# A change to a kernel

A Trainium2 kernel in raw Bass. Each change is traced through the code before it is run; then its result is given, and at the end why.

## The inputs

From the reference program:

~~~python
D_MODEL = 1024
BATCH = 1
SEQ = 256
DEPTH = 2
GRID_W = 64
CTX_LEN = 256
N_MIXERS = 3
EXPAND = 2
E_WIDTH = EXPAND * D_MODEL
HEAD_DIM = 128
N_Q_HEADS = E_WIDTH // HEAD_DIM
N_KV_HEADS = max(1, N_Q_HEADS // 4)
Q_PER_KV = N_Q_HEADS // N_KV_HEADS
KV_WIDTH = N_KV_HEADS * HEAD_DIM
WINDOW = 128
ATTN_BLOCK = 128
ROPE_THETA = 10000.0
S5_GROUP = 16
S5_GROUPS = E_WIDTH // S5_GROUP
S5_STATE = 64
S5_CHUNK = 128
HG_HEAD_DIM = 128
HG_HEADS = E_WIDTH // HG_HEAD_DIM
HG_CHUNK = 64
ATTN_IN = 2 * E_WIDTH + 2 * KV_WIDTH
S5_IN = 2 * E_WIDTH
HG_IN = 5 * E_WIDTH
NORM_EPS = 1e-5
NEG_INF = -1e30
A_GROUPS = 8
A_GROUP_DIM = 64
A_WIDTH = A_GROUPS * A_GROUP_DIM
A_CHUNK = 128
B_HEADS = 8
B_HEAD_DIM = 64
B_WIDTH = B_HEADS * B_HEAD_DIM
B_BRANCHES = ((128, 1), (512, 4), (2048, 16))
B_BLOCK = 128
C_HEADS = 4
C_DK = 128
C_DV = 256
C_GATE_RANK = 16
C_TAU = 16.0
C_CHUNK = 64
D_FF = 2816
CONV_W = 3
EPS = 1e-6
NEG = -1e30
N_EVEN = (DEPTH + 1) // 2
N_ODD = DEPTH // 2
def setup_inputs(seed=0):
    out = dict(first_inputs(seed))
    for name, value in second_inputs(seed + 1).items():
        if name != "x":
            out[name + "_2"] = value
    return out
def setup_inputs(seed=0):
    import zlib
    import numpy as np
    out = dict(_drawn_inputs(seed))
    spreads = {}
    factors = {'ctx': 8.0,
     'c_ctx': 4.273,
     'ada_b': 8.0,
     'attn_sink': 8.0,
     's5_w_in': 3.814,
     's5_lam_re': 64.0,
     's5_lam_im': 64.0,
     's5_log_step': 64.0,
     's5_b_re': 64.0,
     's5_b_im': 64.0,
     's5_c_re': 64.0,
     's5_c_im': 64.0,
     's5_d': 4.176,
     's5_glu_w': 8.0,
     's5_glu_b': 8.0,
     'ev_a_ln_g_2': 3.061,
     'ev_a_ln_b_2': 8.0,
     'ev_q_g_2': 7.619,
     'ev_k_g_2': 7.746,
     'ffn_conv_b_2': 6.837}
    for name, (base, spread) in spreads.items():
        noise = np.random.default_rng([zlib.crc32(name.encode()), seed]).standard_normal(out[name].shape)
        drawn = base * np.exp(spread * noise) if base else spread * noise
        out[name] = jnp.asarray(drawn.astype(out[name].dtype))
    for name, factor in factors.items():
        out[name] = (out[name] * factor).astype(out[name].dtype)
    return out
~~~

## The kernel

This version passes the check below. Parts that the changes do not touch are left out, as marked.

~~~python
from contextlib import ExitStack, contextmanager
import numpy as np
import concourse.bass as bass
from concourse import mybir
F32 = mybir.dt.float32
F32R = mybir.dt.float32r
I32 = mybir.dt.int32
ALU = mybir.AluOpType
ACT = mybir.ActivationFunctionType
AX = mybir.AxisListType.X
P = 128
DM = 1024
# ... lines 13 to 30 left out
    def __init__(self, eng, sem, passed=None):
        self.eng, self.sem, self.base, self.k, self.passed = eng, sem, 0, 0, passed
# ... lines 33 to 81 left out
        def sem(s, n):
            s.sems.append(nc.alloc_semaphore(name=f"{name}_{n}"))
            return s.sems[-1]
# ... lines 85 to 108 left out
        for sem, n in free:
# ... lines 110 to 400 left out
def attention_projection(core, hparts, q, kn, v, z, xc):
    nc, d = core.nc, core.d
    with phase(core, "qkvz") as ph:
# ... lines 404 to 408 left out
        mm_done, act_free, dve_free, tables = ph.sem("mm_done"), ph.sem("act_free"), ph.sem("dve_free"), ph.sem("tables")
# ... lines 410 to 415 left out
        with ph.block() as block:
            @block.sync
            def _(sp):
                sp.dma_start(cos[:], d["rope_cos"][:]).then_inc(tables, 16)
                sp.dma_start(sin[:], d["rope_sin"][:]).then_inc(tables, 16)
# ... lines 421 to 460 left out
            def _(dve):
# ... lines 462 to 466 left out
                dve.wait_ge(tables, 32)
# ... lines 468 to 824 left out
SG = 16
SN = E // SG
# ... lines 827 to 831 left out
CG = P // SG
LEVELS = 5
LAGW = (2 * CH - 1) * SG
# ... lines 835 to 842 left out
def s5_tables(core, ph):
    nc, d = core.nc, core.d
    names = "lr li er ei k ea r absr co si den nr sr si2 t1 t2".split()
    T = {n: ph.sb("tab_" + n, [P, P]) for n in names}
    V = lambda n: T[n][:]
# ... lines 848 to 855 left out
    bA, bb = ph.sb("bA", [P, 2, SN, SG]), ph.sb("bb", [P, 2, SN, SG])
    bt = ph.sb("bt", [P, 2, SN // 2, SG])
# ... lines 858 to 866 left out
    def on_scalar(act):
# ... lines 868 to 870 left out
        nc.scalar.activation(V("ea"), V("er"), ACT.Exp).then_inc(from_act, 1)
        act.wait_ge(to_act, 2)
        nc.scalar.activation(V("si"), V("r"), ACT.Sin)
        nc.scalar.activation(V("co"), V("absr"), ACT.Sin, scale=-1.0, bias=half_pi[:, 0:1]).then_inc(from_act, 1)
# ... lines 875 to 920 left out
    def on_vector(dve):
# ... lines 922 to 938 left out
        mul(by_step(V("er")), by_step(V("lr")), step)
        dve.sem_inc(to_act, 1)
        mul(by_step(V("ei")), by_step(V("li")), step)
        chain.run(v.tensor_scalar(V("k"), V("ei"), 1.0 / TWO_PI, ROUND, ALU.mult, ALU.add))
        chain.run(v.tensor_scalar(V("k"), V("k"), -ROUND, None, ALU.add))
        chain.run(v.scalar_tensor_tensor(out=V("r"), in0=V("k"), scalar=-TP1, in1=V("ei"), op0=ALU.mult, op1=ALU.add))
        for part in (TP2, TP3):
            chain.run(v.scalar_tensor_tensor(out=V("r"), in0=V("k"), scalar=-part, in1=V("r"), op0=ALU.mult, op1=ALU.add))
        chain.run(v.tensor_scalar(V("r"), V("r"), PI_BELOW, -PI_BELOW, ALU.min, ALU.max))
        chain.run(v.tensor_scalar(V("t1"), V("r"), -1.0, None, ALU.mult))
        add(V("absr"), V("r"), V("t1"), ALU.max)
        dve.sem_inc(to_act, 1)
        mul(V("t1"), V("lr"), V("lr"))
        mul(V("t2"), V("li"), V("li"))
        add(V("den"), V("t1"), V("t2"))
        chain.run(v.reciprocal(V("den"), V("den")))
        dve.wait_ge(from_act, 3)
        re, im = pw[:, 0, 0, :], pw[:, 0, 1, :]
        mul(re, V("co"), V("ea"))
        mul(im, V("si"), V("ea"))
        chain.run(v.tensor_scalar(V("nr"), re, -1.0, None, ALU.add))
        mul(V("t1"), V("nr"), V("lr"))
        mul(V("t2"), im, V("li"))
        add(V("sr"), V("t1"), V("t2"))
        mul(V("sr"), V("sr"), V("den"))
        mul(V("t1"), im, V("lr"))
        mul(V("t2"), V("nr"), V("li"))
        add(V("si2"), V("t1"), V("t2"), ALU.subtract)
        mul(V("si2"), V("si2"), V("den"))
        for n in (1, 2, 4):
            product(pw[:, n:2 * n], pw[:, n - 1, 0, :], pw[:, n - 1, 1, :], pw[:, 0:n], n)
        v.tensor_copy(qw[:, 0, 0, :], V("sr"))
        v.tensor_copy(qw[:, 0, 1, :], V("si2"))
        product(qw[:, 1:CH], V("sr"), V("si2"), pw[:, 0:CH - 1], CH - 1)
# ... lines 973 to 976 left out
    def bbar_on_vector(dve):
# ... lines 978 to 980 left out
        for h in range(2):
            gs = slice(h * half, (h + 1) * half)
            wide = lambda n: scale[:, n, gs].unsqueeze(1).unsqueeze(3).to_broadcast([P, 2, half, SG])
# ... lines 984 to 995 left out
class InputWeights:
    RING = 4
    def __init__(self, core, ph, first, blocks, b, q, t2):
        self.core, self.first, self.blocks, self.b, self.q, self.t2 = core, first, blocks, b, q, t2
        self.b_in, self.q_in, self.out = [[ph.sem(f"wp_{n}{s}") for s in range(self.RING)] for n in ("b_in", "q_in", "out")]
        self.t2_made, self.scaled, self.made = [ph.sem("wp_" + n) for n in ("t2_made", "scaled", "made")]
    def load(self, sp, n):
        d, s = self.core.d, n % self.RING
        if n >= self.RING:
            sp.wait_ge(self.made, 2 * (n - self.RING + 1))
            sp.wait_ge(self.out[s], 16 * (n // self.RING))
        at = (self.first + n) * WB
        q, b = d["s5_q"], d["s5_bT"]
        for c in range(2):
            sp.dma_start(self.q[s][:, c * WB * P:(c + 1) * WB * P],
                         bass.AP(tensor=q.tensor, offset=q.offset + (c * SN + at) * P, ap=[[2 * SN * P, CH], [0, SG], [1, WB * P]])).then_inc(self.q_in[s], 16)
        sp.dma_start(self.b[s], bass.AP(tensor=b.tensor, offset=b.offset + at * 2 * P,
                                        ap=[[0, CH], [SN * 2 * P, SG], [1, WB * 2 * P]])).then_inc(self.b_in[s], 16)
    def begin(self, sp):
        for n in range(self.RING):
            self.load(sp, n)
    def store(self, sp, n):
        s, at = n % self.RING, self.first + n
# ... lines 1019 to 1024 left out
    def last(self, sp):
        for s in range(self.RING):
            sp.wait_ge(self.out[s], 16 * ((self.blocks + self.RING - 1 - s) // self.RING))
    def make(self, pool, n):
        g, s = self.core.nc.gpsimd, n % self.RING
# ... lines 1030 to 1032 left out
        pool.wait_ge(self.q_in[s], 32 * (n // self.RING + 1))
        pool.wait_ge(self.b_in[s], 16 * (n // self.RING + 1))
# ... lines 1035 to 1042 left out
class EarlyQuads:
# ... lines 1044 to 1059 left out
    def turn(self, sp, n):
        for c in range(2):
            sp.wait_ge(self.made, 2 * n + c + 1)
            sp.dma_start(self.core.d["s5_V"][n][:, c], self.v[c][:]).then_inc(self.out[c], 16)
# ... lines 1064 to 1068 left out
    def make(self, pool):
        nc, g, shape = self.core.nc, self.core.nc.gpsimd, [P, 4, CH, SG]
        pool.wait_ge(self.tab_in, 16)
        chain = Chain(pool, self.steps)
        lay = lambda m: m.rearrange("p (g t n) -> p g t n", g=4, t=CH)
        for n in range(self.count):
            k, q = n // 2, n % 2
            if q == 0:
                pool.wait_ge(self.c_in[k % 2], 16 * (k // 2 + 1))
            power = lambda c: self.ptab[:, :, c, 4 * n:4 * n + 4].rearrange("p t g -> p g t").unsqueeze(3).to_broadcast(shape)
            coef = lambda c: self.cc[:, k % 2, c, q * 64:q * 64 + 64].rearrange("p (g n) -> p g n", g=4).unsqueeze(2).to_broadcast(shape)
            for c in range(2):
                if n:
                    pool.wait_ge(self.out[c], 16 * n)
                g.tensor_tensor(lay(self.v[c][:]), power(c), coef(0), ALU.mult)
                chain.run(g.tensor_tensor(lay(self.tmp[:]), power(1 - c), coef(1), ALU.mult))
                g.tensor_tensor(self.v[c][:], self.v[c][:], self.tmp[:], ALU.subtract if c else ALU.add).then_inc(self.made, 1)
                pool.wait_ge(self.made, 2 * n + c + 1)
CPAD = P + SG
class SsmUnits:
    UNITS = 2 * CT
    @staticmethod
    def at(n):
        if 0 <= n < CT:
            return [n]
        n -= CT
        return [CT + 2 * n, CT + 2 * n + 1] if 0 <= n < CT // 2 else []
def s5_unit(core, u):
    return core.ring[:, 0, (u % 4) * KT * P:(u % 4 + 1) * KT * P]
def s5_input_weights(core, s):
    return core.ring[:, 1, s * 2 * KT * P:(s + 1) * 2 * KT * P]
def s5_unit_load(core, sp, u):
    sp.dma_start(s5_unit(core, u), core.d["s5_w"][u]).then_inc(core.s5_unit_landed[u % 4], 16)
def s5_weights_load(core, sp, k):
    sp.dma_start(s5_input_weights(core, k % 2), core.d["s5_W"][k].rearrange("p h x -> p (h x)")).then_inc(core.s5_w_landed[k % 2], 16)
def s5_prefetch(core, sp):
    for u in range(4):
        s5_unit_load(core, sp, u)
    for k in range(2):
        s5_weights_load(core, sp, k)
def gate_region(core, u):
    return core.ring[:, 1 - u % 4 // 2, (u % 2) * ET * P:(u % 2 + 1) * ET * P]
def gate_load(core, sp, u):
    sp.dma_start(gate_region(core, u), core.d["s5_glu_w"][u]).then_inc(core.gate_landed[u % 4], 16)
def s5_mixer(core, hparts, xc, low, wparts, gT):
    nc, d = core.nc, core.d
    BACK, LAG, OUT = 2, 9, 10
    RING = 6
    STEPS = CT + OUT + 1
    lo, hi = slice(0, SS), slice(SS, P)
    with phase(core, "ssm") as ph:
        rest_of_S = ph.sb("rest_of_S", [P, 2 * 2 * NCH * QG - LT * DM])
        w_lead, w_rest = [m[:].rearrange("p (s k c) -> p s k c", s=2, k=KT) for m in wparts]
        gate_lead, gate_rest = [m[:].rearrange("p (k c) -> p k c", k=ET) for m in wparts]
        g_parts = [m[:].rearrange("p k n -> p (k n)").rearrange("p (k n) -> p k n", k=ET) for m in hparts]
        us = ph.sb("us", [P, CH, NCH])
        ub = [ph.sb(f"ub{s}", [P, CG, NCH]) for s in range(3)]
        ul = ph.sb("ul", [P, 9, CG, LC])
        S = nc.alloc_sbuf_tensor_at("ssm_S", [P, 2, 2, NCH, QG], F32, offset=low)
        t2 = ph.sb("t2", [P, 2, LC // 2, QG])
        apow = ph.sb("apow", [P, 2, LEVELS, 3, QG])
        hs = ph.sb("hs", [P, 2, QG, LC])
        V = ph.sb("V", [P, RING, 2, 4, P])
        ptab = ph.sb("ptab", [P, 2, CH, 2, QG])
        b_all, b_fw, b_bw = [ph.sb(n, [P, 2, 2, CPAD]) for n in ("b_all", "b_fw", "b_bw")]
        cc = ph.sb("cc", [P, 4, 2, P])
        cn = ph.sb("cn", [P, 2, P])
        lags = ph.sb("lags", [P, 2, LAGW])
        feed = ph.sb("feed", [P, SN // 4, SG])
        mask = ph.sb("mask", [P, SG])
        gb = ph.sb("gb", [P, 4, NL])
        zb = ph.sb("zb", [P, 2, NL])
        vt = ph.sb("vt", [P, 512])
        T = core.x[:, 0, :].rearrange("p (g m) -> p g m", g=CG)
        yv = core.x[:, 1, :].rearrange("p (t m) -> p t m", t=CH)
        ps_u = ph.ps("ps_u", [P, NTOK])
        t1 = ph.ps("t1", [P, 2, LC // 2, QG])
        ps_s = [ph.ps(f"ps_s{h}", [P, 2, 4, NCH]) for h in range(2)]
        ps_l = ph.ps("ps_l", [P, 2, LAGW])
        ps_y = [ph.ps(f"ps_y{h}", [P, 4, P]) for h in range(2)]
        sem = ph.sem
        lead_made, rest_made, u_done, u_kept, z_done, z_made = [sem(n) for n in "lead_made rest_made u_done u_kept z_done z_made".split()]
        s_done, s_kept, ul_made, scanned, hs_made, steps = [sem(n) for n in "s_done s_kept ul_made scanned hs_made steps".split()]
        l_done, l_kept, cn_made, v_steps, v_made = [sem(n) for n in "l_done l_kept cn_made v_steps v_made".split()]
        y_done, y_kept, turned, g_made, cleared, feed_made = [sem(n) for n in "y_done y_kept turned g_made cleared feed_made".split()]
        u_stored, lag_stored, T_landed, g_stored, z_stored, feed_in = [sem(n) for n in "u_stored lag_stored T_landed g_stored z_stored feed_in".split()]
        ub_landed = [sem(f"ub_landed{s}") for s in range(3)]
        b_landed, tables, apow_in, V_landed = [[sem(f"{n}{s}") for s in range(2)] for n in ("b_landed", "tables", "apow_in", "V_landed")]
        c_landed = [sem(f"c_landed{s}") for s in range(4)]
        MADE = EarlyQuads.FIRST
        spilled, g_in, g_lead_made, g_rest_made, gate_lead_made, gate_rest_made = [sem(n) for n in "spilled g_in g_lead_made g_rest_made gate_lead_made gate_rest_made".split()]
        mod = ModulatedParts(core, ph, 1, xc, hparts, [m[:].rearrange(o) for m, o in ((ps_s[0], "p c g n -> p (c g n)"), (ps_s[1], "p c g n -> p (c g n)"),
                                                                                      (ps_y[0], "p g n -> p (g n)"), (ps_y[1], "p g n -> p (g n)"))],
                             [hs[:].rearrange("p c g s -> p (c g s)")[:, i * NTOK:(i + 1) * NTOK] for i in range(4)])
        units = SsmUnits.at
        is_ct = lambda k: 0 <= k < CT
        lagged = d["lags"]
        def windows(k):
            return bass.AP(tensor=lagged.tensor, offset=lagged.offset + k * SG * CG * LAGW, ap=[[SG, CH], [LAGW, SG * CG], [1, P]])
        with ph.block() as block:
            @block.sync
            def _(sp):
                def small_loads(k):
                    s = k % 2
                    cols = slice(k * P, (k + 1) * P)
                    b = d["s5_bb"].rearrange("p c g m -> p c (g m)")
                    sp.dma_start(b_all[:, s, :, 0:P], b[:, :, cols]).then_inc(b_landed[s], 16)
                    sp.dma_start(b_fw[lo, s, :, 0:P], b[lo, :, cols]).then_inc(b_landed[s], 16)
                    sp.dma_start(b_bw[hi, s, :, 0:P], b[hi, :, cols]).then_inc(b_landed[s], 16)
                def c_load(k):
                    sp.dma_start(cc[:, k % 4], d["s5_cA"][k]).then_inc(c_landed[k % 4], 16)
                def table_load(q):
                    sp.dma_start(ptab[:, q % 2], d["s5_p"][:, q]).then_inc(tables[q % 2], 16)
                def apow_load(q):
                    sp.dma_start(apow[:, q % 2], d["s5_a"][:, q]).then_inc(apow_in[q % 2], 16)
                def quad_load(r):
                    sp.dma_start(V[:, r % RING], d["s5_V"][r - MADE]).then_inc(V_landed[r % 2], 16)
                sp.dma_start(d["x1"], core.x[:]).then_inc(spilled, 16)
                for q in range(2):
                    table_load(q)
                for k in range(4):
                    c_load(k)
                sp.wait_ge(cleared, 3)
                for k in range(2):
                    small_loads(k)
                for q in range(2):
                    apow_load(q)
                sp.dma_start(mask[:], d["mask16"]).then_inc(feed_in, 16)
                for j in range(4):
                    of = d["s5_d"].rearrange("o (r j n) -> o j r n", j=4, n=SG)[:, j]
                    sp.dma_start(feed[32 * j:32 * j + 32], of.to_broadcast([32, SN // 4, SG])).then_inc(feed_in, 16)
                for n in range(STEPS + 1):
                    k, kl = n - OUT, n - LAG
                    for u in units(n):
                        if u + 4 < SsmUnits.UNITS:
                            sp.wait_ge(rest_made, u + 1)
                            s5_unit_load(core, sp, u + 4)
                    if n >= 3 and is_ct(n - 1):
                        sp.wait_ge(s_done, 2 * (n - 2))
                        s5_weights_load(core, sp, n - 1)
                    if n == CT + BACK + 1:
                        sp.wait_ge(s_done, 2 * CT)
                        for u in range(2):
                            gate_load(core, sp, u)
                    if is_ct(n - 1):
                        sp.wait_ge(u_kept, n)
                        to = d["u"][n - 1]
                        sp.dma_start(bass.AP(tensor=to.tensor, offset=to.offset, ap=[[CH * NCH, CG], [CG * CH * NCH, SG], [1, CH * NCH]]), us[:]).then_inc(u_stored, 16)
                    done = units(n - 1)
                    if done and done[0] >= CT:
                        sp.wait_ge(z_made, n - CT)
                        sp.dma_start(d["z"][done[0] - CT:done[-1] - CT + 1].rearrange("u p n -> p u n"), zb[:]).then_inc(z_stored, 16)
                    if k == 11:
                        sp.wait_ge(hs_made, 12)
                        for q in range(2):
                            sp.wait_ge(g_stored, 16 * (q + 1))
                            sp.dma_start(gT[:, 4 * q:4 * q + 4, :], d["g"][4 * q:4 * q + 4].rearrange("j p n -> p j n")).then_inc(g_in, 16)
                    if k in (6, 10):
                        q = (k - 6) // 4
# ... lines 1228 to 1236 stand in the diff
                        if kl + 4 < CT:
                            if kl < MADE // 2:
                                sp.wait_ge(v_made, 4 * (kl + 1))
                            c_load(kl + 4)
                    if n >= BACK + 8 and (n - BACK - 8) % 4 == 0 and (n - BACK) // 4 < NQ:
                        sp.wait_ge(scanned, (n - BACK) // 4 - 1)
                        apow_load((n - BACK) // 4)
                    if is_ct(n - 1):
                        sp.wait_ge(u_stored, 16 * n)
                        if n >= 4:
                            sp.wait_ge(s_done, 2 * (n - 3))
                            sp.wait_ge(ul_made, n - 3)
                        src = d["u"][n - 1]
                        sp.dma_start(ub[(n - 1) % 3][:], bass.AP(tensor=src.tensor, offset=src.offset,
                                                                 ap=[[NCH, CH], [CH * NCH, SG * CG], [1, NCH]])).then_inc(ub_landed[(n - 1) % 3], 16)
                    if kl == 0:
                        sp.wait_ge(spilled, 16)
                        sp.wait_ge(mod.turned, KT)
                    if is_ct(kl):
                        sp.wait_ge(lag_stored, 64 * (kl + 1))
                        sp.wait_ge(y_done, kl)
                        sp.dma_start(T, windows(kl)).then_inc(T_landed, 16)
                    if is_ct(k) and k + 3 < CT and 2 * (k + 3) >= MADE:
                        sp.wait_ge(y_done, k + 1)
                        for r in (2 * k + 6, 2 * k + 7):
                            quad_load(r)
                    if is_ct(k) and k % 4 == 3 and k // 4 + 2 < MADE // 8:
                        sp.wait_ge(v_made, 4 * (k + 1))
                        table_load(k // 4 + 2)
                sp.wait_ge(rest_made, SsmUnits.UNITS)
                for u in range(2, 4):
                    gate_load(core, sp, u)
                sp.wait_ge(z_stored, 16 * (CT // 2))
            @block.gpsimd
            def _(pool):
                g = nc.gpsimd
                mod.rests(pool)
                for b in (b_all, b_fw, b_bw):
                    g.memset(b[:], 0.0).then_inc(cleared, 1)
                chain = Chain(pool, v_steps)
                shape = [P, 4, CH, SG]
                tmp = vt[:].rearrange("p (g t n) -> p g t n", g=4, t=CH)
                for r in range(MADE):
                    k, h, q = r // 2, r % 2, r // 8
                    if r == 2:
                        pool.wait_ge(feed_in, 80)
                        g.tensor_tensor(feed[:], feed[:], mask[:].unsqueeze(1).to_broadcast([P, SN // 4, SG]), ALU.mult).then_inc(feed_made, 1)
                    if r % 8 == 0:
                        pool.wait_ge(tables[q % 2], 16 * (q // 2 + 1))
                    if h == 0:
                        pool.wait_ge(c_landed[k % 4], 16 * (k // 4 + 1))
                    if r >= RING:
                        pool.wait_ge(y_done, k - 2)
                    gs = slice(r % 8 * 4, r % 8 * 4 + 4)
                    power = lambda c: ptab[:, q % 2, :, c, gs].rearrange("p t g -> p g t").unsqueeze(3).to_broadcast(shape)
                    coef = lambda c: cc[:, k % 4, c, h * 64:h * 64 + 64].rearrange("p (g n) -> p g n", g=4).unsqueeze(2).to_broadcast(shape)
                    for c in range(2):
                        v = V[:, r % RING, c].rearrange("p g (t n) -> p g t n", t=CH)
                        g.tensor_tensor(v, power(c), coef(0), ALU.mult)
                        chain.run(g.tensor_tensor(tmp, power(1 - c), coef(1), ALU.mult))
                        g.tensor_tensor(v, v, tmp, ALU.subtract if c else ALU.add).then_inc(v_made, 1)
                        pool.wait_ge(v_made, 2 * r + c + 1)
            @block.tensor
            def _(pe):
                def project(u, out, cols, done):
                    s = u % 2
                    pe.wait_ge(rest_made, u + 1)
                    for k in range(KT):
                        if u == 0:
                            if k == 4:
                                mod.transposes(pe, range(4, KT))
                            pe.wait_ge(mod.rest_made, k + 1)
                        for w, x in ((w_lead, 0), (w_lead, 1), (w_rest, 0)):
                            last = nc.tensor.matmul(out, w[:, s, k, :], hparts[x][:, k, cols], start=k == 0 and x == 0 and w is w_lead,
                                                    stop=k == KT - 1 and w is w_rest)
                    last.then_inc(done, 1)
                def lag_kernels(k):
                    s = k % 2
                    pe.wait_ge(b_landed[s], 48 * (k // 2 + 1))
                    if 2 * k < MADE:
                        pe.wait_ge(v_made, 4 * (k + 1))
                    else:
                        for i in range(2):
                            pe.wait_ge(V_landed[i], 16 * (k - MADE // 2 + 1))
                    pe.wait_ge(cn_made, k + 1)
                    if k:
                        pe.wait_ge(l_kept, k)
                    else:
                        pe.wait_ge(feed_made, 1)
                    for q in range(2):
                        r = 2 * k + q
                        out = lambda j, cols: ps_l[32 * j:32 * j + 32, q, cols]
                        at = lambda j: slice((4 * q + j) * SG, (4 * q + j) * SG + 32)
                        for c in range(2):
                            for j in range(4):
                                nc.tensor.matmul(out(j, slice(0, P - SG)), b_bw[:, s, c, at(j)], V[:, r % RING, c, j, SG:P], start=c == 0, stop=c == 1)
                        for c in range(2):
                            for j in range(4):
                                cols = slice((4 * q + j) * SG, (4 * q + j + 1) * SG)
                                nc.tensor.matmul(out(j, slice(P - SG, P)), b_all[:, s, c, at(j)], cn[:, s, cols] if c else cc[:, k % 4, 0, cols], start=c == 0, stop=False)
                        for j in range(4):
                            nc.tensor.matmul(out(j, slice(P - SG, P)), core.ident[:, 32 * j:32 * j + 32], feed[:, r, :], start=False, stop=True)
                        for c in range(2):
                            for j in range(4):
                                last = nc.tensor.matmul(out(j, slice(P, LAGW)), b_fw[:, s, c, at(j)], V[:, r % RING, c, j, 0:P - SG], start=c == 0, stop=c == 1)
                    last.then_inc(l_done, 1)
                def outputs(k):
                    pe.wait_ge(hs_made, k + 1)
                    if k >= 4 and k % 2 == 0:
                        pe.wait_ge(y_kept, k // 2 - 1)
                    pe.wait_ge(T_landed, 16 * (k + 1))
                    pe.wait_ge(ul_made, k + 1)
                    for q in range(2):
                        r = 2 * k + q
                        bank, slot = ps_y[r % 8 // 4], r % 4
                        for src in range(3):
                            for j in range(4):
                                lhs = ul[:, k % 9, 4 * q + j, :] if src == 2 else hs[:, src, (r % 8) * 4 + j, :]
                                rhs = T[:, 4 * q + j, :] if src == 2 else V[:, r % RING, src, j, :]
                                last = nc.tensor.matmul(bank[32 * j:32 * j + 32, slot, :], lhs, rhs, start=src == 0, stop=src == 2)
                    last.then_inc(y_done, 1)
                def gate_half(u, i):
                    if u - CT >= 2:
                        pe.wait_ge(z_made, (u - CT) // 2)
                    elif i == 0:
                        pe.wait_ge(u_kept, CT)
                    project(u, ps_u[:, i * NL:(i + 1) * NL], slice(0, NL), z_done)
                def turn_outputs(k):
                    pe.wait_ge(y_kept, k // 2)
                    pe.wait_ge(s_kept, min(2 * (k + OUT - BACK + 1), 2 * CT))
                    for j in range(4):
                        rows = slice(32 * j, 32 * j + 32)
                        out = ps_s[j % 2][:].rearrange("p c g n -> p (c g n)")[:, j // 2 * NL:(j // 2 + 1) * NL]
                        if j >= 2:
                            pe.wait_ge(turned, k - 4 + j - 1)
                        for t in range(CH):
                            last = nc.tensor.transpose(out[:, t * LC:(t + 1) * LC], yv[rows, t, :], core.ident[rows, rows])
                        last.then_inc(turned, 1)
                mod.transposes(pe, range(0, 4))
                for n in range(STEPS):
                    k = n - OUT
                    if is_ct(n - LAG):
                        lag_kernels(n - LAG)
                    if n < CT:
                        pe.wait_ge(core.s5_unit_landed[n % 4], 16 * (n // 4 + 1))
                        pe.wait_ge(u_kept, n)
                        project(n, ps_u[:], slice(0, NTOK), u_done)
                    if n >= CT and units(n):
                        gate_half(units(n)[0], 0)
                    if is_ct(k):
                        outputs(k)
                    if is_ct(n - BACK):
                        m = n - BACK
                        pe.wait_ge(core.s5_w_landed[m % 2], 16 * (m // 2 + 1))
                        pe.wait_ge(ub_landed[m % 3], 16 * (m // 3 + 1))
                        W = s5_input_weights(core, m % 2).rearrange("p (g c x) -> p g c x", g=CG, c=2)
                        if k > 4 and k % 4 == 1:
                            pe.wait_ge(g_made, k // 4 * 2)
                        for h in range(2):
                            if m:
                                pe.wait_ge(s_kept, 2 * m - 1 + h)
                            for g in range(4):
                                for c in range(2):
                                    last = nc.tensor.matmul(ps_s[h][:, c, g, :], W[:, 4 * h + g, c, :], ub[m % 3][:, 4 * h + g, :], start=True, stop=True)
                            last.then_inc(s_done, 1)
                    if n >= CT and units(n):
                        gate_half(units(n)[1], 1)
                    if k >= 4 and k % 4 == 0:
                        turn_outputs(k)
            @block.scalar
            def _(act):
                sc = nc.scalar
                def lead(u):
                    act.wait_ge(core.s5_unit_landed[u % 4], 16 * (u // 4 + 1))
                    if u >= 2:
                        act.wait_ge(u_done, min(u - 1, CT))
                        if u - 1 > CT:
                            act.wait_ge(z_done, u - 1 - CT)
                    sc.activation(w_lead[:, u % 2], s5_unit(core, u).rearrange("p (k c) -> p k c", k=KT), ACT.Copy).then_inc(lead_made, 1)
                def negate(k):
                    act.wait_ge(c_landed[k % 4], 16 * (k // 4 + 1))
                    if k >= 2:
                        act.wait_ge(l_done, k - 1)
                    sc.activation(cn[:, k % 2], cc[:, k % 4, 1, :], ACT.Copy, scale=-1.0).then_inc(cn_made, 1)
                def states(k):
                    q, gs = k // 4, slice(k % 4 * CG, k % 4 * CG + CG)
                    act.wait_ge(scanned, q + 1)
                    if q:
                        act.wait_ge(y_done, k - 3)
                    fw = S[lo, q % 2, :, CC - 1:CC - 1 + LC, gs].rearrange("p c s g -> p c g s")
                    bw = S[hi, q % 2, :, CC - 1:CC - 1 + LC, gs].rearrange("p c s g -> p c g s")
                    sc.activation(hs[lo, :, gs, :], fw, ACT.Copy)
                    sc.activation(hs[hi, :, gs, :], bw[:, :, :, ::-1], ACT.Copy).then_inc(hs_made, 1)
                def gate_inputs(k):
                    if k == 8:
                        act.wait_ge(g_stored, 16)
                    if k > 8:
                        act.wait_ge(hs_made, 12)
                    act.wait_ge(turned, k)
                    for h in range(2):
                        src = ps_s[h][:].rearrange("p c g n -> p (c g n)").rearrange("p (j t c) -> p j t c", j=2, t=CH)
                        to = gb[:, h::2, :] if k <= 8 else gT[:, k - 4 + h:k:2, :]
                        sc.activation(to.rearrange("p j (c t) -> p j t c", t=CH), src, ACT.Copy).then_inc(g_made, 1)
                lead(0)
                mod.leads(act)
                for n in range(STEPS):
                    k, kl = n - OUT, n - LAG
                    if is_ct(kl):
                        if kl:
# ... lines 1446 to 1451 stand in the diff
                        states(k)
                    if is_ct(k + 1) and (k + 1) % 4 and k >= 0:
                        states(k + 1)
                    following = units(n + 1)
                    if following:
                        lead(following[0])
                    if n == LAG - 2:
                        for m in range(2):
                            negate(m)
                    if is_ct(kl) and kl + 2 < CT:
                        negate(kl + 2)
                    if n < CT:
                        act.wait_ge(u_done, n + 1)
                        if n:
                            act.wait_ge(u_stored, 16 * n)
                        sc.activation(us[:, ::-1, :].rearrange("p s (h c) -> p h c s", h=2)[:, 1], ps_u[:, 0:NL].rearrange("p (c s) -> p c s", s=CH), ACT.Copy)
                        sc.activation(us[:, ::-1, :].rearrange("p s (h c) -> p h c s", h=2)[:, 0], ps_u[:, NL:NTOK].rearrange("p (c s) -> p c s", s=CH), ACT.Copy).then_inc(u_kept, 1)
                    if is_ct(n - BACK):
                        m = n - BACK
                        act.wait_ge(ub_landed[m % 3], 16 * (m // 3 + 1))
                        if m >= 9:
                            act.wait_ge(y_done, m - 8)
                        sc.activation(ul[:, m % 9], ub[m % 3][:, :, CC:NCH], ACT.Copy).then_inc(ul_made, 1)
                        q, at = m // 4, m % 4 * CG
                        if m >= 8:
                            act.wait_ge(hs_made, m - 7)
                        for h in range(2):
                            act.wait_ge(s_done, 2 * m + h + 1)
                            gs = slice(at + 4 * h, at + 4 * h + 4)
                            to = lambda rows, steps: S[rows, q % 2, :, steps, gs].rearrange("p c s g -> p c g s")
                            sc.activation(to(lo, slice(0, NCH)), ps_s[h][lo], ACT.Copy)
                            sc.activation(to(hi, slice(0, CC))[:, :, :, ::-1], ps_s[h][hi, :, :, 0:CC], ACT.Copy)
                            sc.activation(to(hi, slice(CC, NCH))[:, :, :, ::-1], ps_s[h][hi, :, :, CC:NCH], ACT.Copy).then_inc(s_kept, 1)
                    if n >= CT and units(n):
                        act.wait_ge(z_done, 2 * (n - CT) + 2)
                        if n > CT:
                            act.wait_ge(z_stored, 16 * (n - CT))
                        sc.activation(zb[:].rearrange("p i n -> p (i n)"), ps_u[:], ACT.Silu).then_inc(z_made, 1)
                    if len(following) > 1:
                        lead(following[1])
                    if is_ct(k) and k % 2 == 1:
                        h = k % 4 // 2
                        act.wait_ge(y_done, k + 1)
                        if k >= 4:
                            act.wait_ge(turned, k // 4 * 4)
                        sc.activation(yv[:, :, 4 * SG * h:4 * SG * (h + 1)].rearrange("p t (g n) -> p g t n", g=4), ps_y[h][:].rearrange("p g (t n) -> p g t n", t=CH),
                                      ACT.Gelu_apprx_tanh).then_inc(y_kept, 1)
                    if k == CT - 2:
                        act.wait_ge(z_done, CT)
                        act.wait_ge(core.gate_landed[0], 16)
                        sc.activation(gate_lead, gate_region(core, 0).rearrange("p (k c) -> p k c", k=ET), ACT.Copy).then_inc(gate_lead_made, 1)
                        for q in range(3):
                            act.wait_ge(g_in, 32)
                            act.wait_ge(g_made, 6)
                            sc.activation(g_parts[0][:, 4 * q:4 * q + 4], gT[:, 4 * q:4 * q + 4], ACT.Copy).then_inc(g_lead_made, 1)
                gate_inputs(CT)
            @block.vector
            def _(dve):
                chain = Chain(dve, steps)
                v = nc.vector
                def rest(u):
                    dve.wait_ge(lead_made, u + 1)
                    raw = s5_unit(core, u).rearrange("p (k c) -> p k c", k=KT)
                    v.tensor_tensor(w_rest[:, u % 2], raw, w_lead[:, u % 2].bitcast(F32), ALU.subtract).then_inc(rest_made, 1)
                def advance(q, level, first, step, count):
                    at = S[:, q % 2]
                    stop = first + step * (count - 1) + 1
                    back = 1 << level
                    to = at[:, :, first:stop:step, :] if count > 1 else at[:, :, first:first + 1, :]
                    of = at[:, :, first - back:stop - back:step, :] if count > 1 else at[:, :, first - back:first - back + 1, :]
                    shape = [P, 2, count, QG]
                    a, b = t1[:, :, 0:count, :], t2[:, :, 0:count, :]
                    v.tensor_tensor(a, apow[:, q % 2, level, 0, :].unsqueeze(1).unsqueeze(1).to_broadcast(shape), of, ALU.mult)
                    chain.run(v.tensor_tensor(b, apow[:, q % 2, level, 1:3, :].unsqueeze(2).to_broadcast(shape), of[:, ::-1], ALU.mult))
                    chain.run(v.tensor_tensor(a, a, b, ALU.add))
                    chain.run(v.tensor_tensor(to, to, a, ALU.add))
                def scan(q, part):
                    if part == 0:
                        dve.wait_ge(s_kept, 8 * (q + 1))
                        dve.wait_ge(apow_in[q % 2], 16 * (q // 2 + 1))
# ... lines 1532 to 2325 left out
def build(nc, d, out, start=0):
    for name, shape in (("mod", [2, 2, 3 * DM]), ("s5_q", [CH, 2, SN, P]), ("s5_p", [P, NQ, CH, 2, QG]), ("s5_a", [P, NQ, LEVELS, 3, QG]),
                        ("s5_bb", [P, 2, SN, SG]), ("s5_W", [CT, P, 4, WB * 2 * P]), ("s5_V", [SN // 4 - EarlyQuads.FIRST, P, 2, 4 * P]), ("x1", [P, LT, DM]), ("u", [CT, SG, CG, CH * NCH]),
                        ("lags", [CT, SG, CG, LAGW]), ("g", [ET, P, NL]), ("z", [ET, P, NL])):
# ... lines 2330 to 2393 left out
def constants():
# ... lines 2395 to 2413 left out
    c["mask16"] = (r[:, None] % 32 == np.arange(SG)[None, :]).astype(np.float32)
# ... lines 2415 to 2419 left out
def laid_out(i):
# ... lines 2421 to 2431 left out
    order = np.arange(E).reshape(NQ, 8, 4, SG).transpose(0, 2, 1, 3).reshape(E)
# ... lines 2433 to 2439 left out
    o["s5_bA"] = pair("b", (0, 2, 1, 3)).reshape(2, P, SN, SG).transpose(1, 0, 2, 3)
    o["s5_bT"] = pair("b", (3, 1, 0, 2)).reshape(2, SG, SN, P).transpose(1, 2, 0, 3)
# ... lines 2442 to 2478 left out
~~~

## The check

Each version is built for the chip and then run in the instruction-level simulator with its race detector on. The run must end, and the outputs must be finite and agree with the reference within bounds. A version can fail by a data race, a semaphore race, a deadlock, NaN or inf, wrong values, a read of memory that it has not written, or a refusal by the build. The simulator fills memory that was never written with NaN and refuses most reads of bytes that still belong to an earlier tile.

## Change 1, to the kernel above

~~~diff
--- before.py
+++ after.py
@@ -1228,9 +1228,6 @@
                         sp.wait_ge(g_made, 2 * (q + 1))
                         sp.dma_start(d["g"][4 * q:4 * q + 4].rearrange("j p n -> p j n"), gb[:]).then_inc(g_stored, 16)
                     if is_ct(kl):
-                        sp.wait_ge(l_kept, kl + 1)
-                        for j in range(4):
-                            sp.dma_start(lagged[kl].rearrange("m (q j) w -> j m q w", j=4)[j], lags[32 * j:32 * j + SG]).then_inc(lag_stored, 16)
                         if kl + 2 < CT:
                             sp.wait_ge(l_done, kl + 1)
                             small_loads(kl + 2)
@@ -1446,6 +1443,9 @@
                             act.wait_ge(lag_stored, 64 * kl)
                         act.wait_ge(l_done, kl + 1)
                         sc.activation(lags[:], ps_l[:], ACT.Copy).then_inc(l_kept, 1)
+                        act.wait_ge(l_kept, kl + 1)
+                        for j in range(4):
+                            act.dma_start(lagged[kl].rearrange("m (q j) w -> j m q w", j=4)[j], lags[32 * j:32 * j + SG]).then_inc(lag_stored, 16)
                     if k > 4 and k % 4 == 1:
                         gate_inputs(k - 1)
                     if is_ct(k) and k % 4 == 0:
~~~

### Trace

1. Hunk 1, sync queue: removes `sp.wait_ge(l_kept, kl + 1)` and four DMAs from `lags[32 * j:32 * j + SG]` to DRAM `lagged[kl]`, each adding 16 to `lag_stored`. `small_loads(kl + 2)` and `c_load(kl + 4)` remain. Hunk 2, scalar queue: after the activation from `ps_l` to `lags`, adds a wait on `l_kept` and the same four DMAs. Buffers: `lags`, `ps_l`, `lagged`. Semaphores: `l_kept`, `lag_stored`. No shape or allocation changes.

2. Legality of the new operands. The issuing engine becomes ACT, source SBUF, destination DRAM, both F32, no cast and no transpose. The Trainium skill's DMA page puts plain copies on HWDGE from SP or ACT. Each source spans 16 partitions from 32j; the last is 96..111. The later source dims are q and w inside one partition's row, so partitions come from dim 0 only. The access patterns are the old ones.

3. Does the DMA read `lags` before the activation has finished writing? Trip kl = 0: no `lag_stored` wait, `l_done >= 1`, activation, `l_kept` becomes 1, `act.wait_ge(l_kept, 1)`, then four DMAs. Trip kl = 7: the wait is 8, after eight increments. Last trip, with CT = 16 (E / P = 2048 / 128), kl = 15: the wait is 16. One increment per trip and one producer, so the wait means completion of this trip's activation. The increment sits before the wait on the same queue and cannot block itself.

4. Is `lags` overwritten while a DMA still reads it? Trip kl = 1 first executes `act.wait_ge(lag_stored, 64 * kl)`, 64, which is four DMAs of 16. Trip 7 waits 448, trip 15 waits 960. Batch kl starts only after all of batch kl - 1 has counted, so no early partial increments of a newer batch can fill an older threshold. The shared semaphore closes for the ACT waits.

5. The sync reader: `sp.wait_ge(lag_stored, 64 * (kl + 1))`, then `sp.dma_start(T, windows(kl))`. At kl = 0 the threshold is 64; at kl = 15 it is 1024, the final total. Batch kl + 1 could begin on ACT before sync checks 64 * (kl + 1), but only after that value was already reached, and the value only grows. The DRAM written is `lagged[kl]`, a separate slab per trip, so the windows read of kl does not meet the write of kl + 1.

6. What went with the removed `l_kept` wait on sync? `small_loads(kl + 2)` overwrites slot kl % 2 of `b_all`, `b_fw` and `b_bw`. Their readers are PE matmuls of `lag_kernels(kl)`, and `sp.wait_ge(l_done, kl + 1)` stays. PE also consumed its `b_landed` wait before those matmuls. ACT does not read these buffers.

7. `c_load(kl + 4)` overwrites `cc[:, kl % 4]`. At kl = 0, readers are `negate(0)` on ACT, the pool products for r = 0 and 1, and PE. PE waited `cn_made >= 1` before `l_done` 1, covering ACT's read and its `c_landed` wait. The pool is covered by `v_made >= 4`, or for later k has no reads. The condition kl + 4 < CT implies kl + 2 < CT, so `l_done` was awaited. The removed wait is not needed there.

8. Other later sync loads: `apow_load` waits `scanned`; the `ub` load waits `s_done` and `ul_made`; `quad_load` waits `y_done`, for slots (2k) % 6 and (2k + 1) % 6. The T load waits `y_done` kl, and its `lag_stored` wait still implies the ACT copy. None loses an order.

9. Does the move create a cycle? Sync at kl used to need `l_kept`; now it needs `lag_stored`, supplied by ACT in the same trip n = kl + 9. ACT needs `l_done` kl + 1, from PE's `lag_kernels`, which comes before PE's `outputs` in that step. Its inputs are earlier loads, the pool's products while 2 * kl < MADE, the pool's `feed_made` at kl = 0, ACT's earlier `negate` and, for kl > 0, `l_kept` kl. Neither needs this trip's T load. For kl = 0, `outputs(0)` runs at n = 10 after `T_landed`, while the store was issued at n = 9. No backward edge appears.

10. Neighbours on ACT: `gate_inputs` and `states` follow the DMAs and do not write `lags`. At the phase end sync has waited 1024, so no store is outstanding when the semaphores are released.

11. Weighing: the riskiest new access is the ACT-issued read of `lags` right after the activation that writes it, closed by `act.wait_ge(l_kept, kl + 1)`; the reuse is closed by the `64 * kl` wait. No fault was found, so the forecast is that the version passes.

Verdict before the run: it passes the check (chance of passing: 95 in 100).

### Result

The version failed with a semaphore race.

~~~text
SemaphoreRace: SP (I-5551) increments semaphore 170:ssm_V_landed0 from 16 to 32 and is not ordered after PE (I-8048)'s wait for it >= 16, which can be met by SP (I-5531) (incremented it to 16) and also by this update: on hardware the wait may pass after either.
~~~

## Trying a fix

PE (I-8048) waits in `lag_kernels` for the first count of `V_landed[0]`, 16, from SP (I-5531), the load of quad MADE. SP (I-5551), the load of MADE + 2, adds the next 16. Before that load SP waits only for `y_done` MADE // 2 - 1, which PE gives one step before the wait named. The removed SP stores were queued after the first load; SP's wait for their `lag_stored` counts also showed that load finished. With the stores on ACT that is lost. The `u_stored` wait ends at n = 16, likely too early here. A repair can order each count after the previous one. The wait belongs in `quad_load`, covering both parities and all later pairs; waiting for PE's next `l_done` would delay the load needlessly.

~~~diff
--- before.py
+++ after.py
@@ -1183,4 +1183,6 @@
                     sp.dma_start(apow[:, q % 2], d["s5_a"][:, q]).then_inc(apow_in[q % 2], 16)
                 def quad_load(r):
+                    if r >= MADE + 2:
+                        sp.wait_ge(V_landed[r % 2], 16 * ((r - MADE) // 2))
                     sp.dma_start(V[:, r % RING], d["s5_V"][r - MADE]).then_inc(V_landed[r % 2], 16)
                 sp.dma_start(d["x1"], core.x[:]).then_inc(spilled, 16)
~~~

For r = MADE + 2 and MADE + 3 the thresholds are 16, for the next pair 32. Every counted load was issued earlier on SP, so the wait cannot deadlock. Each new increment then follows those that PE's wait counted. No semaphore or buffer is added, and the ACT stores stay. The remaining risk is an odd value of MADE, which is left out, or another order that the SP stores supplied; the other printed loads have consumer waits. Chance of passing: 90 in 100.

The patched version passed the check.

The run confirms that ordering each load of `V` after the previous count on its semaphore removes the reported race; the patched version was not run on a chip. The patch cures the fault and keeps the stores on ACT. It gives up overlap between successive loads of one parity, and sync's later instructions wait with it; the two loads of one pair can still be in flight together. No other printed place needs mending.

## Why change 1 failed

The message says that either update can meet PE's wait. The Trainium skill's DMA page gives the reason, which is partial counts: two DMAs in flight on one semaphore can jointly supply 16 before the first has landed, so the next increment must follow the wait or the increments that it counted. A chip could read stale `V`; not run. That sync's wait for its own stores protected the earlier kernel is inferred; no run isolates it.

The trace in hindsight. Step 8 went wrong: "`quad_load` waits `y_done`, for slots (2k) % 6 and (2k + 1) % 6 ... None loses an order". It checked the overwritten `V` slot and never the semaphore the load increments. It assumed that an unchanged data order also ordered the counts.

The printed code showed the gap: loads run to trip k + 3 after `y_done` k + 1, while `V_landed[r % 2]` gives every trip the same two semaphores. Step 4 applied the partial-increment test to `lag_stored` only, where ACT waits for the whole previous batch; loads of `V` had no such wait until the patched version gave `quad_load` one.

Step 11's "No fault was found" rested on that omission. The removed wait was rightly found unnecessary for the buffers in steps 6 and 7, but no step asked what else the moved stores did on sync's queue.

To carry over. When a change moves waits or DMA issues between queues, check each prefetch semaphore whose timing shifts: the next increment must be ordered after the consumer's previous wait, or be issued only once the previous load has landed in full; an order after the last read of the slot it overwrites is enough only where it also gives one of these two. Where neither order holds, the loads that can be in flight together need separate semaphores, unless the consumer waits for the whole batch. The two semaphores of `V` separate only the two loads of one trip, not the loads of successive trips.
